# A change to a kernel

A Trainium2 kernel in raw Bass. Each change is traced through the code before it is run; then its result is given, and at the end why.

## The inputs

From the reference program:

~~~python
D_MODEL = 1024
BATCH = 1
SEQ = 256
DEPTH = 2
DEC_BATCH = 8
DEC_SEQ = 4
PAST_LEN = 2048
PAGE_SIZE = 128
A_WIDTH = D_MODEL
A_GROUPS = 8
A_GROUP_DIM = A_WIDTH // A_GROUPS
A_CHUNK = 128
R_HEADS = 4
R_QK_DIM = D_MODEL // R_HEADS
R_V_DIM = 2 * R_QK_DIM
R_QK_WIDTH = R_HEADS * R_QK_DIM
R_V_WIDTH = R_HEADS * R_V_DIM
R_CHUNK = 128
ROPE_BASE = 10000.0
IN_COLS = 2 * A_WIDTH + 2 * R_QK_WIDTH + 2 * R_V_WIDTH + 2 * D_MODEL
N_GROUPS = 4
EXPERTS_PER_GROUP = 8
N_EXPERTS = N_GROUPS * EXPERTS_PER_GROUP
TOP_K = 2
EXPERT_DIM = 256
EPS = 1e-6
kernel_name = "hybrid_gmlp_retention_hmoe_decode_step"
_drawn_inputs = setup_inputs
def setup_inputs(seed: int = 0) -> dict:
    key = jax.random.key(seed)
    ks = jax.random.split(key, 24)
    nrm = jax.random.normal
    D = D_MODEL
    f32 = jnp.float32
    return {
        "x_prompt": nrm(ks[0], (BATCH, SEQ, D), f32),
        "x_sample": nrm(ks[1], (DEC_BATCH, DEC_SEQ, D), f32),
        "state_ret": 0.05 * nrm(ks[2], (DEPTH, DEC_BATCH, R_HEADS, R_QK_DIM, R_V_DIM), f32),
        "c_prompt": nrm(ks[3], (BATCH, D), f32),
        "c_sample": nrm(ks[4], (DEC_BATCH, D), f32),
        "w_mod": 0.5 * D ** -0.5 * nrm(ks[5], (DEPTH, D, 6 * D), f32),
        "b_mod": 0.02 * nrm(ks[6], (DEPTH, 6 * D), f32),
        "norm1_g": 1.0 + 0.02 * nrm(ks[7], (DEPTH, D), f32),
        "w_in": D ** -0.5 * nrm(ks[8], (DEPTH, D, IN_COLS), f32),
        "ln_v_g": 1.0 + 0.02 * nrm(ks[9], (DEPTH, A_WIDTH), f32),
        "ln_v_b": 0.02 * nrm(ks[10], (DEPTH, A_WIDTH), f32),
        "w_s": A_CHUNK ** -0.5 * nrm(ks[11], (DEPTH, A_GROUPS, A_CHUNK, A_CHUNK), f32),
        "b_s": 1.0 + 0.02 * nrm(ks[12], (DEPTH, A_GROUPS, A_CHUNK), f32),
        "w_a_out": A_WIDTH ** -0.5 * nrm(ks[13], (DEPTH, A_WIDTH, D), f32),
        "w_b_out": R_V_WIDTH ** -0.5 * nrm(ks[14], (DEPTH, R_V_WIDTH, D), f32),
        "w_o": D ** -0.5 * nrm(ks[15], (DEPTH, D, D), f32),
        "norm2_g": 1.0 + 0.02 * nrm(ks[16], (DEPTH, D), f32),
        "w_router_group": D ** -0.5 * nrm(ks[17], (DEPTH, D, N_GROUPS), f32),
        "b_router_group": 0.01 * nrm(ks[18], (DEPTH, N_GROUPS), f32),
        "w_router_expert": D ** -0.5 * nrm(ks[19], (DEPTH, D, N_EXPERTS), f32),
        "b_router_expert": 0.01 * nrm(ks[20], (DEPTH, N_EXPERTS), f32),
        "w_gate": D ** -0.5 * nrm(ks[21], (DEPTH, N_EXPERTS, D, EXPERT_DIM), f32),
        "w_up": D ** -0.5 * nrm(ks[22], (DEPTH, N_EXPERTS, D, EXPERT_DIM), f32),
        "w_down": EXPERT_DIM ** -0.5 * nrm(ks[23], (DEPTH, N_EXPERTS, EXPERT_DIM, D), f32),
        "final_g": 1.0 + 0.02 * nrm(jax.random.fold_in(key, 99), (D,), f32),
    }
def setup_inputs(seed=0):
    import zlib
    import numpy as np
    out = dict(_drawn_inputs(seed))
    spreads = {}
    factors = {'ln_v_g': 2.761,
     'ln_v_b': 2.86,
     'b_s': 7.474,
     'norm2_g': 3.329,
     'b_router_group': 8.0,
     'b_router_expert': 6.963,
     'final_g': 2.856}
    for name, (base, spread) in spreads.items():
        noise = np.random.default_rng([zlib.crc32(name.encode()), seed]).standard_normal(out[name].shape)
        drawn = base * np.exp(spread * noise) if base else spread * noise
        out[name] = __import__('jax').numpy.asarray(drawn.astype(out[name].dtype))
    for name, factor in factors.items():
        out[name] = (out[name] * factor).astype(out[name].dtype)
    return out
~~~

## The kernel

This version passes the check below. Parts that the changes do not touch are left out, as marked.

~~~python
import math
from contextlib import ExitStack
import numpy as np
import concourse.bass as bass
from concourse import mybir
D = 1024
SEQ = 256
DEPTH = 2
NB, NT = 8, 4
NS = NB * NT
TOK = SEQ + NS
PAST = 2048
P = 128
KT = D // P
HEADS, DK, DV = 4, 256, 512
QKW, VW = HEADS * DK, HEADS * DV
GROUPS, PER_GROUP, FE = 4, 8, 256
NE = GROUPS * PER_GROUP
ROWS = 1 + NB
EPS = 1e-6
SLOT = 4096
RING = 4
# ... lines 23 to 31 stand in the diff
SLOT_STEPS = (
# ... lines 33 to 37 left out
TOKEN_SLOTS = len(SLOT_STEPS)
# ... lines 39 to 45 stand in the diff
        + [("va", "p0"), ("mod", (0, 1)), ("va", "p1"), ("mod", (0, 3)), ("va", "s"), ("fold", "start"), ("scale", "high"), ("affine", "high")]
# ... lines 47 to 53 left out
    late = [("mod", (l, i)) for i in (range(4, MODS) if l == 0 else range(AHEAD, 10))]
    columns = [(kind, i) for kind in ("q", "k") for i in range(2)] + [("vr", i) for i in range(4)]
    spread = []
    for n, step in enumerate(columns):
# ... lines 58 to 60 left out
    retention = (
        [("kts", 0), ("scs", 0), ("kt", 0), ("sc", 0)]
        + [("gr", 0), ("st", 0), ("gr", 1), ("st", 1), ("gr", 2), ("st", 2), ("gr", 3), ("st", 3)]
# ... lines 64 to 76 stand in the diff
LAST_MODS = [[("mod", (1, i)) for i in range(4, AHEAD)], []]
# ... lines 78 to 88 left out
RIDE = P + NS
SEVEN_KINDS = ("u", "ga", "a", "q", "k", "vr", "gr")
# ... lines 91 to 97 stand in the diff
    kind, i = step
    if seven(step):
# ... lines 100 to 111 stand in the diff
        return ["y0"]
    if kind == "y":
        return ["y1"]
# ... lines 115 to 125 stand in the diff
        return ["lg"]
    return ["t"]
# ... lines 128 to 138 left out
for _l in range(DEPTH):
    if _l == 0:
        use((0, "ss1"), YBANK)
    for _s in STEPS[_l]:
# ... lines 143 to 146 left out
        for _t in tiles_of(_s, _l):
# ... lines 148 to 152 left out
        if _s[0] == "mod" or _s[0] == "fold" and waiting is not None and FOLD_OF[waiting[1][1]][0:2] == (_l, _s[1]):
            use_fold(YBANK if _s in (("fold", "next"), ("fold", "gate")) else None)
# ... lines 155 to 163 stand in the diff
                use((_l, _s, "modp"), _n)
# ... lines 165 to 169 left out
LOADS, LAST_TILE = [], {}
for _l in range(DEPTH):
    for _s in STEPS[_l]:
        kind, i = _s
# ... lines 174 to 176 left out
        elif _s == ("va", "p0"):
            LOADS.append((_l, ("v", 0)))
            LAST_TILE[_l, ("v", 0)] = (_l, ("v", 0), "s")
# ... lines 180 to 186 stand in the diff
            LAST_TILE[_l, ("pair", _p, _q)] = (_l, ("pair", _p), "gu" if _q < 2 else "y1")
    for _s in LAST_MODS[_l]:
        LOADS.append((_l, _s))
        LAST_TILE[_l, _s] = (_l, _s, "modp")
# ... lines 191 to 202 left out
    l, step = key
# ... lines 204 to 209 left out
CONSTS = {}
# ... lines 211 to 224 left out
PARAMS = {}
# ... lines 226 to 239 left out
        at, width = CONSTS[name]
# ... lines 241 to 248 left out
    half = DK // 2
# ... lines 250 to 284 left out
QK_AT = 0
MERGED_AT = QK_AT + 2 * KT * TOK
VV_AT = MERGED_AT + KT * TOK
SG_AT = VV_AT + 2 * VW + DV
# ... lines 289 to 295 left out
SAMPLES = slice(SEQ, TOK)
TTILES = ((0, P), (1, P), (2, NS))
def build(nc, stream, consts, params, x_in, c_in, gfin, y_out, state_out, state_sample_out, v_out):
    f32, i32 = mybir.dt.float32, mybir.dt.int32
    ALU, ACT, AX = mybir.AluOpType, mybir.ActivationFunctionType, mybir.AxisListType
    with ExitStack() as ctx:
        def sb(name, shape, dt=f32):
            return ctx.enter_context(nc.sbuf_tensor(name, shape, dt))
        def sem(name):
            return ctx.enter_context(nc.semaphore(name))
# ... lines 306 to 309 left out
        hT = sb("hT", [P, KT, TOK])
# ... lines 311 to 317 left out
        work = sb("work", [P, WORK])
        rope = sb("rope", [P, 2, TOK])
# ... lines 320 to 330 left out
        offi = sb("offi", [1, NE], i32)
# ... lines 332 to 337 stand in the diff
            return cst[:, at:at + width]
        def R(name):
            at, width = PARAMS[name]
            return prm[:, at:at + width]
        def cut(ap, *shape):
            if len(shape) == 1:
                return ap
            names = "abc"[:len(shape)]
            return ap.rearrange(f"p ({' '.join(names)}) -> p {' '.join(names)}", **dict(zip(names, shape)))
        def W(at, *shape):
            return cut(work[:, at:at + int(np.prod(shape))], *shape)
        qT = W(QK_AT, KT, TOK)
        kT = W(QK_AT + KT * TOK, KT, TOK)
        bT = W(QK_AT, 2 * KT, TOK)
        merged = W(MERGED_AT, KT, TOK)
# ... lines 353 to 357 left out
        sgb = cut(ovd[:, :], KT, TOK)
# ... lines 359 to 383 left out
        def quarters(step):
            if step[0] == "b":
                return cut(kzm_flat[:, 0:RIDE], 1, RIDE), cut(kzm_flat[:, RIDE:RIDE + P], 1, P), cut(kzm_flat[:, RIDE + P:RIDE + 2 * P], 1, P)
            at = (SG_AT if step[0] in ("q", "k") else QK_AT) + 6 * RIDE
            return W(at, 2, RIDE), W(at + 2 * RIDE, 2, P), W(at + 4 * RIDE, 2, P)
        def turned():
            return W(SG_AT + 12 * RIDE, 2, RIDE), W(SG_AT + 14 * RIDE, 2, RIDE)
        place = [0]
        def X(*shape):
            at = place[0]
            place[0] += int(np.prod(shape))
# ... lines 395 to 402 stand in the diff
        ot1, ot2 = W(place[0], NOVER, NE), W(place[0] + NOVER * NE, NOVER, NE)
# ... lines 404 to 408 left out
        yslot = X(D)
        first_xs = cut(yslot, KT, P)
        part = X(TOK)
        diag = cut(prm[:, bs_at:bs_at + 3 * 4 * P], 3 * 4, P)
        over_hid = cut(ovd[:, 2 * D:2 * D + 4 * 64], 4, 64)
        xs.append(W(place[0], KT, P))
        prod, ein, e2, oh8, oh8b = X(3, NE), X(3, 8), X(3, 8), X(3, 8), X(3, 8)
        g4, g4b, eg, col = X(3, 4), X(3, 4), X(3, 4), X(16, 3)
        oh12, cnt, slots, picked = X(2, 3, NE), X(3, NE), X(3, NE), X(3, NE)
        oh1, oh2 = oh12[:, 0, :, :], oh12[:, 1, :, :]
        diff, nbb, nn = X(NE), X(P), X(P)
# ... lines 420 to 425 stand in the diff
# ... lines 426 to 432 left out
        params_loaded = [sem(f"params_loaded{l}") for l in range(DEPTH)]
# ... lines 434 to 459 left out
        exp_in = sem("exp_in")
        exp_out = sem("exp_out")
        counts_ready = sem("counts_ready")
        offsets_ready = sem("offsets_ready")
# ... lines 464 to 470 stand in the diff
# ... lines 471 to 478 left out
        def bank(key):
            return TILES[key][0]
        def wait_reads(eng, keys, free=None):
            least = {}
            for key in keys:
                b, u = TILES[key]
                least[b] = max(least.get(b, 0), u + 1)
            if free is not None:
                b, u = TILES[free]
                least[b] = max(least.get(b, 0), u)
            for b, value in least.items():
                if value > 0:
                    eng.wait_ge(acc_free[b], value)
        def wait_free(pe, key, reads=()):
            wait_reads(pe, reads, free=key)
            return ps[bank(key)]
        def wait_made(eng, key):
            b, u = TILES[key]
            eng.wait_ge(acc_ready[b], u + 1)
            return ps[b]
        def made(ins, key):
            ins.then_inc(acc_ready[bank(key)], 1)
        def taken(ins, key):
            ins.then_inc(acc_free[bank(key)], 1)
# ... lines 503 to 513 left out
        def parts_of(step):
            kind, i = step
            if kind == "v":
                return [cut(vn[:, tt, i * 512 + n * 2 * P:i * 512 + n * 2 * P + 2 * P], 2, P) for tt, n in ((1, 0), (1, 1), (0, 1), (0, 0))]
            if kind in ("vr", "gr"):
                heads = (vr if kind == "vr" else sg).rearrange("p t (h d) -> p t h d", h=HEADS)
                return [heads[:, tt, 2 * n:2 * n + 2, i * P:i * P + P] for tt, n in ((1, 0), (1, 1), (0, 1), (0, 0))]
            if kind == "b":
                return [merged[:, 2 * i + n:2 * i + n + 1, t] for t, n in ((RIGHT, 0), (RIGHT, 1), (LEFT, 1), (LEFT, 0))]
            dst = uT if kind == "u" else merged
            return [dst[:, 4 * i + 2 * n:4 * i + 2 * n + 2, t] for t, n in ((RIGHT, 0), (RIGHT, 1), (LEFT, 1), (LEFT, 0))]
# ... lines 525 to 527 left out
        def tiles(l, step, names):
            return [(l, step, name) for name in names]
# ... lines 530 to 537 left out
        def _(sp):
# ... lines 539 to 555 left out
            for n in range(RING, len(LOADS)):
                if n == RING + 1:
                    load_half(first_v, 1)
                if n == RING + 2:
                    sp.dma_start(cst[:, CFIRST:CW], consts[:, CFIRST:CW]).then_inc(rest_loaded, 16)
# ... lines 561 to 566 stand in the diff
                    sp.wait_ge(half_read, before[0] * PAIRS + before[1][1] + 1)
                else:
                    wait_made(sp, LAST_TILE[before])
                if HALVED[n]:
                    load_half(n, 0)
                    if HALVED[n - RING] and before[1][2] < 2:
                        wait_made(sp, LAST_TILE[before])
# ... lines 574 to 582 left out
        def _(pool):
# ... lines 584 to 593 left out
                pool.tensor_tensor(rstd[:, m:m + 1], rstd[:, m:m + 1], C("half"), ALU.pow).then_inc(rstd_ready, 1)
            for l in range(DEPTH):
# ... lines 596 to 606 left out
                for step in STEPS[l]:
# ... lines 608 to 634 left out
                    elif kind == "o":
                        for f in range(max(1, 4 * i), min(4 * i + 4, KT - 1)):
                            pool.wait_ge(square_ready, norm_of(l, 2) * KT + f + 1)
# ... lines 638 to 643 stand in the diff
                    pool.dma_start(prm[:, 0:PFIRST], params[l + 1, :, 0:PFIRST]).then_inc(head_next, 16)
# ... lines 645 to 651 stand in the diff
                        dn = pool.value_load(otab[0:1, 1, bass.ds(n, 1)], min_val=0, max_val=LAYER_SLOTS - 1)
# ... lines 653 to 655 left out
                        pool.dma_start(ovw, row(stream, l * LAYER_SLOTS + gu)).then_inc(over_gu_loaded, 16)
                        pool.wait_ge(over_down_made, o + 1)
                        pool.dma_start(ovd[:, 0:2 * D], halves[bass.ds(l * LAYER_SLOTS + dn, 1), bass.ds(half, 1), :, :].rearrange("s q p w -> (s q p) w")).then_inc(over_down_loaded, 16)
            pool.wait_ge(v_stored, 16 * DEPTH)
# ... lines 660 to 663 left out
        def _(pe):
            pending = []
            def mm(out, lhsT, rhs, start, stop, **k):
                return nc.tensor.matmul(out, lhsT, rhs, start=start, stop=stop, **k)
            def transposed(out, in_, ident):
                return mm(out, in_, ident, True, True, is_transpose=True)
            def slot(l, key):
                n = LOAD_AT[l, key]
                pe.wait_ge(slot_loaded[n % RING], 16 * (n // RING + 1))
                return ring[n % RING]
# ... lines 674 to 676 left out
            def ss(m, key, f):
# ... lines 678 to 680 left out
# ... lines 681 to 694 stand in the diff
                w = cut(slot(l, ("v", 0))[:, :], KT, 512)
                m = norm_of(l, 1)
                out = wait_free(pe, key) if ks.start == 0 else ps[bank(key)]
# ... lines 698 to 775 left out
            def mod_product(l, step):
                w = cut(slot(l, step)[:, :], KT, 512)
                out = wait_free(pe, (l, step, "modp"))
                for half in range(2):
                    for j in range(4):
                        last = mm(out[32 * j:32 * j + 32, :], cT[:, 2 * j + half, :], w[:, 2 * j + half, :],
                                  half == 0, half == 1, skip_group_check=True)
# ... lines 783 to 799 stand in the diff
# ... lines 800 to 804 left out
            for l in range(DEPTH):
                for step in STEPS[l]:
# ... lines 807 to 833 left out
                    elif kind in ("u", "ga", "q", "k"):
                        if l == 0 and step == ("u", 0):
# ... lines 836 to 848 stand in the diff
# ... lines 849 to 951 left out
                    elif kind == "logits":
# ... lines 953 to 956 left out
                        for k in range(KT):
                            pe.wait_ge(affine_ready, m * KT + k + 1)
# ... lines 959 to 980 stand in the diff
                        for _ in range(i):
                            mm(ps[YBANK][:, P:P + SEQ], ones[:, :], xT[:, 0, 0:SEQ], True, True)
                    elif kind == "place":
                        pe.wait_ge(counts_ready, l * 3 + 1)
# ... lines 985 to 994 left out
# ... lines 995 to 1013 stand in the diff
                    out = wait_free(pe, (l, pair, "gu"))
                    w = [cut(slot(l, ("pair", p, q))[:, :], KT, 512) for q in range(2)]
                    for k in range(KT):
# ... lines 1017 to 1020 left out
                        for q in range(2):
                            last = mm(out[64 * q:64 * q + 64, :], xs_of(p)[:, k, CAP * q:CAP * q + CAP], w[q][:, k, :],
# ... lines 1023 to 1029 stand in the diff
                            made(mm(cut(out[:, 0:4 * rows], 4, rows), ones[0:rows, :], diag[0:rows, 4 * tt:4 * tt + 4, 0:rows], True, True), (l, pair, f"bc{tt}"))
                        pe.wait_ge(tables_ready, l + 1)
# ... lines 1032 to 1038 stand in the diff
                                pe.wait_ge(over_gu_loaded, o * 16 + 16)
# ... lines 1040 to 1062 left out
                        wait_reads(pe, tiles(l, ("pair", p - 1), ("y0", "y1")))
# ... lines 1064 to 1083 left out
                wait_reads(pe, tiles(l, ("pair", PAIRS - 1), ("y0", "y1")))
# ... lines 1085 to 1095 left out
        def _(act):
            def apply(out, in_, func, **k):
                return act.activation(out, in_, func, **k)
# ... lines 1099 to 1102 left out
            def store_final(l, h):
                wait_reads(act, tiles(l, ("f", h), ("f0", "f1")))
                act.dma_start(row(state_out, l * HEADS + h), rf[:, h % 2, :, :].rearrange("p d e -> p (d e)")).then_inc(rf_stored, 16)
# ... lines 1106 to 1139 left out
# ... lines 1140 to 1148 stand in the diff
                    last = apply(xs_of(p)[:, :, CAP * q:CAP * q + CAP], hg[:, :, bass.ds(at[q], CAP)], ACT.Copy)
                last.then_inc(xs_ready, 1)
# ... lines 1151 to 1154 left out
            for l in range(DEPTH):
                n_var = 3
                for step in STEPS[l]:
# ... lines 1158 to 1179 left out
                    elif kind == "v":
                        for tt in range(2):
                            out = wait_made(act, (l, step, f"p{tt}"))
# ... lines 1183 to 1189 left out
                        bend(l, step, parts_of(step), ACT.Gelu_apprx_tanh)
# ... lines 1191 to 1201 stand in the diff
                            act.wait_ge(v_stored, l * 16 + 16)
# ... lines 1203 to 1222 left out
                    elif kind in ("r1", "y"):
# ... lines 1224 to 1231 left out
                        rows = sg[:, c, i * DV:i * DV + DV]
                        apply(rows, rows, ACT.Copy, scale=rstd[:, n_var % 2:n_var % 2 + 1]).then_inc(b_ready, 1)
                        n_var += 1
                    elif kind == "fout":
                        for dt in range(2):
# ... lines 1237 to 1245 stand in the diff
                        store_state(l, NB - 1)
                        wait_reads(act, [(l, "ysample")])
                        act.wait_ge(rstd_ready, l * VARS + n_var + 1)
                        apply(sgs, sgs, ACT.Copy, scale=rstd[:, n_var % 2:n_var % 2 + 1]).then_inc(b_ready, 1)
# ... lines 1250 to 1265 left out
                    elif kind == "logits":
                        out = wait_made(act, (l, step, "lg"))
                        apply(lgs[0:36, 0:2, :], cut(out[0:36, 0:SEQ], 2, P), ACT.Identity, bias=R("br")[0:36, :])
# ... lines 1269 to 1281 stand in the diff
                            if n == 0:
# ... lines 1283 to 1302 stand in the diff
                        act.wait_ge(tables_ready, l + 1)
# ... lines 1304 to 1310 stand in the diff
                                act.wait_ge(over_gu_made, o + 1)
                                apply(xs[0][:, :, :], hg[:, :, bass.ds(at, OCAP)], ACT.Copy).then_inc(over_xs_ready, 1)
                                act.wait_ge(over_gu_made, o + 2)
                                silu_gate(ps[2][:, :], over_hid, 4).then_inc(over_hidden, 1)
                                act.wait_ge(over_hidden, o * TURNS + 4)
                                apply(hidT[:, :], ps[3][:, 0:2 * P], ACT.Copy).then_inc(over_hidden, 1)
                                act.wait_ge(over_down_made, o + 2)
                                apply(yslot[:, 0:512], ps[4][:, :], ACT.Copy).then_inc(over_hidden, 1)
# ... lines 1319 to 1337 left out
        def _(dve):
            def settle():
                dve.drain()
# ... lines 1341 to 1457 left out
            def gated_add(out, gate, f, key, n):
                dve.scalar_tensor_tensor(xT[:, f, 0:SEQ], out[:, 0:SEQ], gate[:, f, 0:1], xT[:, f, 0:SEQ], ALU.mult, ALU.add)
                part_s = rope[:, 0, f % 2 * NS:f % 2 * NS + NS]
# ... lines 1461 to 1475 stand in the diff
# ... lines 1476 to 1503 left out
            def choose(l):
# ... lines 1505 to 1528 left out
                dve.tensor_tensor(above, pick12[:, 0, :, :], pick12[:, 1, :, :], ALU.add).then_inc(counts_ready, 1)
                dve.tensor_tensor(delta, m2, m1, ALU.subtract).then_inc(exp_in, 1)
            def places(l):
# ... lines 1532 to 1535 left out
# ... lines 1536 to 1542 stand in the diff
# ... lines 1543 to 1548 left out
                dve.tensor_copy(nbb[0:NE, :], diff[0:NE, 2:3].broadcast_to([NE, P])).then_inc(counts_ready, 1)
# ... lines 1550 to 1558 left out
# ... lines 1559 to 1565 stand in the diff
# ... lines 1566 to 1623 left out
            for l in range(DEPTH):
                n_var = 3
                for step in STEPS[l]:
# ... lines 1627 to 1796 left out
                    elif kind == "bt" and i % 2 == 1:
# ... lines 1798 to 1817 stand in the diff
# ... lines 1818 to 1842 left out
                    taken(dve.tensor_tensor(hid[:, :, :], hid[:, :, :], up, ALU.mult), (l, pair, "gu"))
                    if p == 0:
                        wait_reads(dve, tiles(l, pair, ("bc0", "bc1", "bc2")))
# ... lines 1846 to 1878 left out
                    taken(dve.tensor_copy(yslot[:, 512:1024], out[:, :]), (l, pair, "y1"))
# ... lines 1880 to 1903 left out
    def feature_major(x):
        return np.ascontiguousarray(x.reshape(-1, KT, P).transpose(2, 1, 0))
# ... lines 1906 to 1909 left out
    starts, at = {}, 0
# ... lines 1911 to 1914 left out
        for (kind, i), n in SLOT_OF.items():
# ... lines 1916 to 1992 left out
~~~

## The check

Each version is built for the chip and then run in the instruction-level simulator with its race detector on. The run must end, and the outputs must be finite and agree with the reference within bounds. A version can fail by a data race, a semaphore race, a deadlock, NaN or inf, wrong values, a read of memory that it has not written, or a refusal by the build. The simulator fills memory that was never written with NaN and refuses most reads of bytes that still belong to an earlier tile.

## Change 1, to the kernel above

~~~diff
--- before.py
+++ after.py
@@ -23,9 +23,8 @@
 CAP = 64
 OCAP = 128
 PACK = 2 * TOK
-HEAD = TOK + CAP
-TAIL = PACK - HEAD
 HGW = PACK + OCAP
+SORTED = -(-PACK // P)
 PAIRS = NE // 2
 NOVER = (2 * TOK) // (CAP + 1)
 MODS = 12
@@ -39,7 +38,7 @@
 MOE_SLOTS = NE // 2 * 3
 LAYER_SLOTS = TOKEN_SLOTS + MOE_SLOTS
 AHEAD = 6
-LATE_FINAL = [(2,), (2, 3)]
+LATE_FINAL = [(2, 3), (2, 3)]
 def layer_steps(l):
     early = (
         [("mod", (0, 0)), ("mod", (0, 2)), ("fold", "first"), ("scale", "low"), ("affine", "low")]
@@ -64,13 +63,14 @@
         + [("r1", 0), ("gb", 0), ("st", 4), ("y", 0), ("f", 0), ("fout", 0), ("kt", 1), ("sc", 1), ("st", 5), ("r1", 1), ("y", 1), ("f", 1), ("fout", 1)]
         + [("kt", 2), ("sc", 2), ("st", 6), ("r1", 2), ("y", 2), ("kt", 3), ("sc", 3), ("st", 7), ("r1", 3), ("y", 3)] + ([] if 3 in LATE_FINAL[l] else [("f", 3), ("fout", 3)])
         + [("ysum", 0), ("gb", 1), ("bts", 0)] + [("bt", i) for i in range(8)]
-        + [("b", i) for i in range(4)]
+        + [("gc", 1)] + [("b", i) for i in range(4)]
     )
     ahead = [("mod", (1, i)) for i in range(4)] if l == 0 else [("mod", (1, 10)), ("mod", (1, 11)), ("f", 3), ("busy", 6)]
     group = ("fold", "next" if l == 0 else "gate")
     route = (
         [("ssq", 2), ("o", 0), ("o", 1), ahead[0], ("rstd", 2), ahead[1], ("f", 2), ("affine", 2), ("fout", 2), ("logits", 0), ("htok", 0)]
-        + [ahead[2]] + ([("busy", 3)] if l == 0 else [("fout", 3)]) + [("place", 0), ahead[3], ("gather", 0), ("offsets", 0), group]
+        + [ahead[2]] + ([("busy", 3)] if l == 0 else [("fout", 3)]) + [("place", 0), ahead[3]] + ([("f", 3), ("fout", 3)] if l == 0 else [])
+        + [("gather", 0), ("offsets", 0), group]
     )
     return begin + gmlp + spread + retention + route
 STEPS = [layer_steps(l) for l in range(DEPTH)]
@@ -91,7 +91,7 @@
 SEVEN_TILES = ["m1", "m3", "c11", "m5", "m6", "m7", "m4"]
 def seven(step):
     kind, i = step
-    return kind in SEVEN_KINDS or kind in ("v", "b") and i >= 1
+    return kind in SEVEN_KINDS or kind == "b" or step == ("v", 1)
 SEVEN_AT = {s: n for n, s in enumerate((l, s) for l in range(DEPTH) for s in STEPS[l] if seven(s))}
 BENT_AT = {s: n for n, s in enumerate((l, s) for l in range(DEPTH) for s in STEPS[l] if seven(s) and s[0] in ("v", "u", "ga", "gr"))}
 def tiles_of(step, l):
@@ -100,12 +100,14 @@
         return (["s"] if kind in ("v", "vr", "gr") else []) + SEVEN_TILES
     if kind in ("v", "vr", "gr"):
         return ["p0", "p1", "s"]
-    if kind in ("u", "ga", "a", "q", "k", "gb", "o"):
+    if step == ("gb", 1):
+        return ["c0", "c1"]
+    if kind == "gc":
+        return ["c2", "c3"]
+    if kind in ("gb", "o"):
         return ["c0", "c1", "c2", "c3"]
     if kind == "mod":
         return ["modp"]
-    if kind == "b":
-        return ["c0", "c1"]
     if kind == "st":
         return [f"{dt}{h}" for dt in range(2) for h in range(HEADS)]
     if kind == "r1":
@@ -115,11 +117,11 @@
     if kind == "f":
         return ["f0", "f1"]
     if kind == "htok":
-        return ["lgt"] + [f"h{j}" for j in range(5)]
+        return ["lgt"] + [f"h{j}" for j in range(6)]
     if kind == "place":
         return ["pos", "cnt"]
     if kind == "gather":
-        return [f"g{k}" for k in range(KT // 2)] + ["ob"] + [f"g{k}" for k in range(KT // 2, KT)]
+        return ["ob"] + [f"s{t}{half}" for t in range(SORTED) for half in range(2)]
     if kind in ("va", "ysum", "offsets", "ssq", "scale", "affine", "fold", "rstd", "busy", "fout"):
         return []
     if kind == "logits":
@@ -155,9 +157,8 @@
         if _s[0] == "mod":
             waiting = (_l, _s)
     for _p in range(PAIRS):
-        early = [(f"g{k}", 3 + k) for k in range(4)] if _p == 0 else []
         late = [("bc0", 2), ("bc1", 1), ("bc2", 3)] if _p == 0 else []
-        for _t, _b in early + [("gu", _p % 2)] + late + [("t", 2), ("y0", 3), ("y1", 4)]:
+        for _t, _b in [("gu", _p % 2)] + late + [("t", 2), ("y0", 3), ("y1", 4)]:
             use((_l, ("pair", _p), _t), _b)
         if _p == PAIRS - 1:
             for _n, _s in enumerate(LAST_MODS[_l]):
@@ -180,7 +181,7 @@
         elif _s in SLOT_OF and (_l, _s) not in LOADS:
             LOADS.append((_l, _s))
             if kind != "st":
-                LAST_TILE[_l, _s] = (_l, _s, tiles_of(_s, _l)[-1])
+                LAST_TILE[_l, _s] = (_l, ("gc", 1), "c3") if _s == ("gb", 1) else (_l, _s, tiles_of(_s, _l)[-1])
     for _p in range(PAIRS):
         for _q in range(3):
             LOADS.append((_l, ("pair", _p, _q)))
@@ -332,6 +333,8 @@
         gfs = sb("gfs", [P, KT])
         ovd = sb("ovd", [P, KT * TOK])
         slotcol = sb("slotcol_now", [P, 1])
+        packed_rows = sb("packed_rows", [P, 2 * 3], i32)
+        sorted_rows = [nc.dram_tensor(f"sorted_rows{l}", (PACK, D), f32).ap() for l in range(DEPTH)]
         ps = [ctx.enter_context(nc.psum_tensor(f"ps{b}", [P, 512], f32)) for b in range(8)]
         def C(name):
             at, width = CONSTS[name]
@@ -395,8 +398,7 @@
             return W(at, *shape)
         xs = [W(0, KT, P)]
         ovw = work[:, KT * P:KT * P + SLOT]
-        psel = X(3, PACK)
-        htok = X(3, D)
+        htok = W(KT * P + D, 3, D)
         place[0] = KT * P + SLOT
         square = {1: W(place[0], KT, TOK), 2: W(SG_AT, KT, TOK)}
         hg = X(KT, HGW)
@@ -420,6 +422,7 @@
         otf, obe, rowoff, vals, packed = X(4, NOVER), X(3, NE), X(NE), X(3, 4), X(2, 3)
         lgs = X(3, P)
         assert place[0] <= WORK
+        sorted_tiles = [yslot, W(0, D), W(D, D), ovd[:, 0:D], ovd[:, D:2 * D]]
         slot_loaded = [sem(f"slot_loaded{r}") for r in range(RING)]
         rest_of_slot = [sem(f"rest_of_slot{r}") for r in range(RING)]
         half_read = sem("half_read")
@@ -464,7 +467,9 @@
         xs_ready = sem("xs_ready")
         over_xs_ready = sem("over_xs_ready")
         tables_ready = sem("tables_ready")
-        sel_ready = sem("sel_ready")
+        packed_ready = sem("packed_ready")
+        sorted_stored = sem("sorted_stored")
+        sorted_loaded = [sem(f"sorted_loaded{t}") for t in range(SORTED)]
         pt_ready = sem("pt_ready")
         silu_ready = sem("silu_ready")
         over_gu_loaded = sem("over_gu_loaded")
@@ -561,6 +566,12 @@
                     sp.dma_start(gfs[:, :], gfin).then_inc(rest_loaded, 16)
                     sp.dma_start(prm[:, PFIRST:PW], params[0, :, PFIRST:PW]).then_inc(params_loaded[0], 16)
                 before = LOADS[n - RING]
+                if LOADS[n][1] == ("pair", 1, 1):
+                    layer = LOADS[n][0]
+                    sp.wait_ge(sorted_stored, (layer + 1) * 16 * 6)
+                    for t in range(SORTED):
+                        rows = min(P, PACK - t * P)
+                        sp.dma_start(sorted_tiles[t][0:rows, :], sorted_rows[layer][t * P:t * P + rows, :]).then_inc(sorted_loaded[t], 16)
                 if before in STATE_TURN:
                     sp.wait_ge(state_stored[n % RING], 16 * STATE_TURN[before])
                 elif HALVED[n] and HALVED[n - RING] and before[1][2] < 2:
@@ -638,6 +649,14 @@
                             if f > 1:
                                 pool.drain()
                             pool.tensor_tensor(square[2][:, 0, :], square[2][:, 0, :], square[2][:, f, :], ALU.add).then_inc(sum_ready, 1)
+                    elif kind == "place":
+                        pool.wait_ge(packed_ready, l + 1)
+                        wait_reads(pool, tiles(l, ("htok", 0), [f"h{j}" for j in range(6)]))
+                        for tt, rows in TTILES:
+                            for choice in range(2):
+                                rows_of = packed_rows[0:rows, 3 * choice + tt:3 * choice + tt + 1]
+                                pool.indirect_dma_start(sorted_rows[l], bass.IndirectOffsetOnAxis(ap=rows_of, axis=0),
+                                                        htok[0:rows, tt, :], None).then_inc(sorted_stored, 16)
                 assert n_var == VARS
                 pool.wait_ge(tables_ready, l + 1)
                 if l + 1 < DEPTH:
@@ -645,7 +664,8 @@
                 first = pool.value_load(novi[0:1, 0:1], min_val=0, max_val=DEPTH * NOVER)
                 number = pool.value_load(novi[0:1, 1:2], min_val=0, max_val=NOVER)
                 with pool.If(number > 0):
-                    wait_made(pool, (l, ("pair", 0), f"g{KT // 2 - 1}"))
+                    pool.wait_ge(sorted_stored, (l + 1) * 16 * 6)
+                    wait_made(pool, (l, ("gather", 0), f"s{SORTED - 1}1"))
                     with pool.Fori(0, number) as n:
                         o = first + n
                         gu = pool.value_load(otab[0:1, 0, bass.ds(n, 1)], min_val=0, max_val=LAYER_SLOTS - 1)
@@ -681,14 +701,15 @@
                 last = mm(ps[bank(key)][:, 0:TOK], ones[:, :], square[2 - (m + 1) % 2][:, f, :], f == 0, f == KT - 1)
                 if f == KT - 1:
                     made(last, key)
-            def feature_major(l, step, act, k_tiles=KT, cols=4, reads=(), merged_waits=False):
-                w = cut(slot(l, step)[:, :], k_tiles, cols * P)
-                for c in range(cols):
-                    out = wait_free(pe, (l, step, f"c{c}"), reads if c == 0 else ())
-                    for k in range(k_tiles):
+            def feature_major(l, step, act, columns=range(4), merged_waits=False):
+                held = ("gb", 1) if step[0] == "gc" else step
+                w = cut(slot(l, held)[:, :], KT, 4 * P)
+                for c in columns:
+                    out = wait_free(pe, (l, step, f"c{c}"))
+                    for k in range(KT):
                         if merged_waits and c == 0 and k in (0, 6):
                             pe.wait_ge(merged_ready, 2 * l + (1 if k == 0 else 2))
-                        last = mm(out[:, 0:TOK], w[:, k, c * P:c * P + P], act[:, k, :], k == 0, k == k_tiles - 1)
+                        last = mm(out[:, 0:TOK], w[:, k, c * P:c * P + P], act[:, k, :], k == 0, k == KT - 1)
                     made(last, (l, step, f"c{c}"))
             def first_v(l, name, ks=range(KT)):
                 key = (l, ("v", 0), name)
@@ -783,17 +804,6 @@
                 made(last, (l, step, "modp"))
                 fold_pending()
                 pending.append((l, step))
-            def gather(keys, four, cols, at):
-                for k in range(4 * four, 4 * four + 4):
-                    out = wait_free(pe, keys[k % 4]) if at == 0 else ps[bank(keys[k % 4])]
-                    for tt in range(2):
-                        mm(out[:, at:at + cols.stop - cols.start], htok[:, tt, k * P:k * P + P], psel[:, tt, cols], tt == 0, False, skip_group_check=True)
-                for k in range(4 * four, 4 * four + 4):
-                    rows = slice(32 * (k % 4), 32 * (k % 4) + 32)
-                    out = ps[bank(keys[k % 4])][:, at:at + cols.stop - cols.start]
-                    last = mm(out, htok[rows, 2, four * P:four * P + P], psel[rows, 2, cols], False, True, skip_group_check=True)
-                    if at + 2 * (cols.stop - cols.start) > 512:
-                        made(last, keys[k % 4])
             def scatter(l, p, fts):
                 for ft in fts:
                     key = (l, ("pair", p), f"c{ft}")
@@ -836,13 +846,15 @@
                             pe.wait_ge(rest_loaded, 32)
                         feature_seven(l, step, hT, sums_h, 1)
                     elif kind == "gb":
-                        feature_major(l, step, hT)
+                        feature_major(l, step, hT, range(4) if i == 0 else range(2))
+                    elif kind == "gc":
+                        feature_major(l, step, hT, range(2, 4))
                     elif kind == "a":
                         wait_reads(pe, [(l, (m, n), "t") for m in ("mix", "mixs") for n in range(4)])
                         feature_seven(l, step, uT, sums_u, 2)
-                    elif step == ("b", 0):
-                        feature_major(l, step, bT, 2 * KT, 2, reads=[(l, ("bts", 0), "t")] + [(l, ("bt", n), "t") for n in range(8)])
                     elif kind == "b":
+                        if i == 0:
+                            wait_reads(pe, [(l, ("bts", 0), "t")] + [(l, ("bt", n), "t") for n in range(8)])
                         feature_seven(l, step, bT, sums_b, 3)
                     elif kind == "o":
                         feature_major(l, step, merged, merged_waits=i == 0)
@@ -959,22 +971,17 @@
                             last = mm(out[0:36, 0:TOK], wr[:, k, :], hT[:, k, :], k == 0, k == KT - 1)
                         made(last, (l, step, "lg"))
                     elif kind == "htok":
-                        for j in range(5):
+                        for j in range(6):
                             if j == 1:
                                 out = wait_free(pe, (l, step, "lgt"), [(l, ("logits", 0), "lg")])
                                 for tt in range(3):
                                     last = transposed(out[:, tt * 64:tt * 64 + 36], lgs[0:36, tt, :], C("ident")[0:36, 0:36])
                                 made(last, (l, step, "lgt"))
                             out = wait_free(pe, (l, step, f"h{j}"))
-                            if j < 4:
-                                tt, half = j // 2, j % 2
-                                for kk in range(4):
-                                    last = transposed(out[:, kk * P:kk * P + P], hT[:, 4 * half + kk, tt * P:tt * P + P], C("ident"))
-                            else:
-                                for half in range(2):
-                                    for kk in range(4):
-                                        last = mm(out[32 * kk:32 * kk + 32, half * P:half * P + P], hT[:, 4 * half + kk, SAMPLES], C("ident"),
-                                                  True, True, skip_group_check=True)
+                            tt, half = j // 2, j % 2
+                            rows = TTILES[tt][1]
+                            for kk in range(4):
+                                last = transposed(out[0:rows, kk * P:kk * P + P], hT[:, 4 * half + kk, tt * P:tt * P + rows], C("ident"))
                             made(last, (l, step, f"h{j}"))
                     elif kind == "busy":
                         wait_reads(pe, [(l, "ss2")])
@@ -995,19 +1002,21 @@
                         mm(out[0:NE, 0:1], cnt[:, 1, :], ones[:, 0:1], False, False)
                         made(mm(out[0:NE, 0:1], cnt[0:NS, 2, :], ones[0:NS, 0:1], False, True), (l, step, "cnt"))
                     elif kind == "gather":
-                        pe.wait_ge(sel_ready, l * 2 + 1)
-                        for four in range(2):
-                            if four == 1:
-                                pe.wait_ge(counts_ready, l * 3 + 2)
-                                out = wait_free(pe, (l, step, "ob"))
-                                mm(out[:, 0:NE], nn[0:NE, :], C("tri")[0:NE, 0:NE], True, True)
-                                mm(out[:, NE:2 * NE], nbb[0:NE, :], C("tri")[0:NE, 0:NE], True, True)
-                                made(mm(out[:, 2 * NE:3 * NE], nbb[0:NE, :], C("tri_incl")[0:NE, 0:NE], True, True), (l, step, "ob"))
-                            else:
-                                wait_reads(pe, tiles(l, ("htok", 0), [f"h{j}" for j in range(5)]))
-                            gather(tiles(l, step, [f"g{k}" for k in range(4 * four, 4 * four + 4)]), four, slice(0, HEAD), 0)
-                        pe.wait_ge(sel_ready, l * 2 + 2)
-                        gather(tiles(l, ("pair", 0), [f"g{n}" for n in range(4)]), 0, slice(HEAD, PACK), 0)
+                        pe.wait_ge(counts_ready, l * 3 + 2)
+                        out = wait_free(pe, (l, step, "ob"))
+                        mm(out[:, 0:NE], nn[0:NE, :], C("tri")[0:NE, 0:NE], True, True)
+                        mm(out[:, NE:2 * NE], nbb[0:NE, :], C("tri")[0:NE, 0:NE], True, True)
+                        made(mm(out[:, 2 * NE:3 * NE], nbb[0:NE, :], C("tri_incl")[0:NE, 0:NE], True, True), (l, step, "ob"))
+                        for t in range(SORTED):
+                            rows = min(P, PACK - t * P)
+                            pe.wait_ge(sorted_loaded[t], (l + 1) * 16)
+                            for half in range(2):
+                                key = (l, step, f"s{t}{half}")
+                                out = wait_free(pe, key)
+                                for c in range(4):
+                                    f = 4 * half + c
+                                    last = transposed(out[:, c * P:c * P + rows], sorted_tiles[t][0:rows, f * P:f * P + P], C("ident")[0:rows, 0:rows])
+                                made(last, key)
                 for p in range(PAIRS):
                     pair = ("pair", p)
                     pe.wait_ge(xs_ready, l * PAIRS + p + 1)
@@ -1023,7 +1032,6 @@
                                       k == 0, k == KT - 1, skip_group_check=True)
                     made(last, (l, pair, "gu"))
                     if p == 0:
-                        gather(tiles(l, pair, [f"g{n}" for n in range(4)]), 1, slice(HEAD, PACK), TAIL)
                         pe.wait_ge(counts_ready, l * 3 + 3)
                         for tt, rows in TTILES:
                             out = wait_free(pe, (l, pair, f"bc{tt}"))
@@ -1032,7 +1040,7 @@
                         first = pe.value_load(novi[0:1, 0:1], min_val=0, max_val=DEPTH * NOVER)
                         number = pe.value_load(novi[0:1, 1:2], min_val=0, max_val=NOVER)
                         with pe.If(number > 0):
-                            wait_reads(pe, tiles(l, pair, [f"g{n}" for n in range(KT // 2)] + ["bc0", "bc1", "bc2"]))
+                            wait_reads(pe, tiles(l, ("gather", 0), tiles_of(("gather", 0), l)) + tiles(l, pair, ["bc0", "bc1", "bc2"]))
                             with pe.Fori(0, number) as n:
                                 o = first + n
                                 pe.wait_ge(over_sum_taken, o * KT + 1)
@@ -1140,9 +1148,9 @@
             def windows(l, p):
                 if p == 0:
                     act.wait_ge(offsets_ready, l + 1)
-                    wait_reads(act, tiles(l, ("gather", 0), [f"g{k}" for k in range(KT)]))
+                    wait_reads(act, tiles(l, ("gather", 0), [f"s{t}{half}" for t in range(3) for half in range(2)]))
                 if p == 1:
-                    wait_reads(act, tiles(l, ("pair", 0), [f"g{k}" for k in range(KT // 2)]))
+                    wait_reads(act, tiles(l, ("gather", 0), [f"s{t}{half}" for t in range(3, SORTED) for half in range(2)]))
                     act.wait_ge(tables_ready, l + 1)
                 at = [act.value_load(offi[0:1, 2 * p + q:2 * p + q + 1], min_val=0, max_val=PACK) for q in range(2)]
                 for q in range(2):
@@ -1191,11 +1199,11 @@
                     elif kind == "ga":
                         first_partial(l, step)
                         bend(l, step, parts_of(step), ACT.Sigmoid)
-                    elif kind == "gb":
-                        for c in range(4):
-                            out = wait_made(act, (l, step, f"c{c}"))
-                            taken(apply(sgb[:, 4 * i + c, :], out[:, 0:TOK], ACT.Sigmoid), (l, step, f"c{c}"))
-                    elif kind in ("a", "q", "k") or kind == "b" and i >= 1:
+                    elif kind in ("gb", "gc"):
+                        for name in tiles_of(step, l):
+                            out = wait_made(act, (l, step, name))
+                            taken(apply(sgb[:, 4 * i + int(name[1]), :], out[:, 0:TOK], ACT.Sigmoid), (l, step, name))
+                    elif kind in ("a", "q", "k", "b"):
                         first_partial(l, step)
                     elif kind == "vr":
                         if i == 0:
@@ -1237,9 +1245,8 @@
                             key = (l, ("f", i), f"f{dt}")
                             out = wait_made(act, key)
                             taken(apply(rf[:, i % 2, dt, :], out[:, :], ACT.Copy), key)
-                    elif kind == "place":
-                        for h in LATE_FINAL[l]:
-                            store_final(l, h)
+                        if i in LATE_FINAL[l]:
+                            store_final(l, i)
                     elif kind == "ysum":
                         if 3 not in LATE_FINAL[l]:
                             store_final(l, 3)
@@ -1269,13 +1276,11 @@
                         copies = cut(out[0:36, SAMPLES], 1, NS).broadcast_to([36, 4, NS])
                         taken(apply(cut(lgs[0:36, 2, :], 4, NS), copies, ACT.Identity, bias=R("br")[0:36, :]), (l, step, "lg"))
                     elif kind == "htok":
-                        for j in range(5):
+                        for j in range(6):
                             out = wait_made(act, (l, step, f"h{j}"))
-                            if j < 4:
-                                tt, half = j // 2, j % 2
-                                taken(apply(htok[:, tt, half * 512:half * 512 + 512], out[:, :], ACT.Copy), (l, step, f"h{j}"))
-                            else:
-                                taken(apply(htok[:, 2, 0:2 * P], out[:, 0:2 * P], ACT.Copy), (l, step, f"h{j}"))
+                            tt, half = j // 2, j % 2
+                            rows = TTILES[tt][1]
+                            taken(apply(htok[0:rows, tt, half * 512:half * 512 + 512], out[0:rows, :], ACT.Copy), (l, step, f"h{j}"))
                     elif kind == "gather":
                         for n in range(2):
                             act.wait_ge(exp_in, l * 2 + n + 1)
@@ -1283,20 +1288,19 @@
                                 apply(eg, g4, ACT.Exp).then_inc(exp_out, 1)
                             else:
                                 apply(col[:, 8, :], col[:, 7, :], ACT.Exp).then_inc(exp_out, 1)
-                        for k in range(KT):
-                            out = wait_made(act, (l, step, f"g{k}"))
-                            taken(apply(hg[:, k, 0:HEAD], out[:, 0:HEAD], ACT.Copy), (l, step, f"g{k}"))
-                        windows(l, 0)
+                        for t in range(SORTED):
+                            rows = min(P, PACK - t * P)
+                            if t == 3:
+                                windows(l, 0)
+                            for half in range(2):
+                                out = wait_made(act, (l, step, f"s{t}{half}"))
+                                taken(apply(hg[:, 4 * half:4 * half + 4, t * P:t * P + rows], cut(out[:, :], 4, P)[:, :, 0:rows], ACT.Copy), (l, step, f"s{t}{half}"))
                 assert n_var == VARS
                 for p in range(PAIRS):
                     pair = ("pair", p)
                     out = wait_made(act, (l, pair, "gu"))
                     silu_gate(out[:, :], hid[:, :, :], 4).then_inc(silu_ready, 1)
                     if p == 0:
-                        for n in range(4):
-                            out = wait_made(act, (l, pair, f"g{n}"))
-                            both = hg.rearrange("p (h f) s -> p h f s", h=2)[:, :, n, HEAD:PACK]
-                            taken(apply(both, cut(out[:, 0:2 * TAIL], 2, TAIL), ACT.Copy), (l, pair, f"g{n}"))
                         for tt, rows in TTILES:
                             out = wait_made(act, (l, pair, f"bc{tt}"))
                             taken(apply(rows4[:, :, tt * P:tt * P + rows], cut(out[:, 0:4 * rows], 4, rows), ACT.Copy), (l, pair, f"bc{tt}"))
@@ -1304,7 +1308,7 @@
                         first = act.value_load(novi[0:1, 0:1], min_val=0, max_val=DEPTH * NOVER)
                         number = act.value_load(novi[0:1, 1:2], min_val=0, max_val=NOVER)
                         with act.If(number > 0):
-                            wait_reads(act, tiles(l, pair, [f"g{k}" for k in range(KT // 2)]))
+                            wait_reads(act, tiles(l, ("gather", 0), [f"s{t}{half}" for t in range(3, SORTED) for half in range(2)]))
                             with act.Fori(0, number) as n:
                                 o = first + n
                                 at = act.value_load(otab[0:1, 3, bass.ds(n, 1)], min_val=0, max_val=PACK)
@@ -1461,15 +1465,6 @@
                 taken(dve.tensor_tensor(cut(part_s, NB, NT), cut(out[:, SAMPLES], NB, NT), of_rows(gate[:, f:f + 1, :])[:, 0, :, :], ALU.mult), key)
                 settle()
                 dve.tensor_tensor(xT[:, f, SAMPLES], xT[:, f, SAMPLES], part_s, ALU.add).then_inc(x_ready, 1)
-            def build_sel(l):
-                for cols in (slice(0, HEAD), slice(HEAD, PACK)):
-                    for tt in range(3):
-                        dve.tensor_scalar(psel[:, tt, cols], C("iota")[:, cols], packed[:, 0, tt:tt + 1], None, ALU.is_equal)
-                    settle()
-                    for tt in range(3):
-                        sel = psel[:, tt, cols]
-                        last = dve.scalar_tensor_tensor(sel, C("iota")[:, cols], packed[:, 1, tt:tt + 1], sel, ALU.is_equal, ALU.add)
-                    last.then_inc(sel_ready, 1)
             def build_pt(buf):
                 dve.scalar_tensor_tensor(part, rows4[:, 0, :], slotcol[:, :], rows4[:, 2, :], ALU.is_equal, ALU.mult)
                 dve.scalar_tensor_tensor(pt[:, buf, :], rows4[:, 1, :], slotcol[:, :], rows4[:, 3, :], ALU.is_equal, ALU.mult)
@@ -1536,7 +1531,7 @@
                 settle()
                 dve.tensor_reduce(packed, pick12, op=ALU.add, axis=AX.X)
                 settle()
-                build_sel(l)
+                dve.tensor_copy(cut(packed_rows[:, :], 2, 3), packed).then_inc(packed_ready, 1)
                 taken(dve.tensor_copy(prod, cut(out[:, 0:3 * NE], 3, NE)), key)
                 key = (l, ("place", 0), "cnt")
                 out = wait_made(dve, key)
@@ -1559,7 +1554,7 @@
                 dve.tensor_tensor(vals[:, :, 2], den, gw, ALU.mult)
                 settle()
                 dve.tensor_tensor(vals[:, :, 3], vals[:, :, 2], ex, ALU.mult)
-                wait_made(dve, (l, ("htok", 0), "h4"))
+                wait_made(dve, (l, ("htok", 0), "h5"))
                 dve.memset(hT[:, :, :], 0.0)
                 dve.memset(hg[:, :, PACK:HGW], 0.0)
             def offsets(l):
@@ -1798,20 +1793,15 @@
                         out = wait_made(dve, (l, step, "t"))
                         tt, q = i // 4, i % 4
                         taken(dve.tensor_copy(bT[:, 4 * q:4 * q + 4, tt * P:tt * P + P], cut(out[:, :], 4, P)), (l, step, "t"))
-                    elif step == ("b", 0):
+                    elif kind == "gc":
                         wait_reads(dve, [(l, ("bts", 0), "t")] + [(l, ("bt", n), "t") for n in range(8)])
                         token_sums(bT, sums_b)
-                        for c in range(2):
-                            if c == 0:
-                                wait_reads(dve, [(l, ("gb", s), f"c{cc}") for s in range(2) for cc in range(4)])
-                            out = wait_made(dve, (l, step, f"c{c}"))
-                            dve.tensor_tensor(rope[:, c, :], out[:, 0:TOK], sgb[:, c, :], ALU.mult)
-                            settle()
-                            taken(dve.tensor_tensor(merged[:, c, :], merged[:, c, :], rope[:, c, :], ALU.add), (l, step, f"c{c}"))
                     elif kind == "b":
                         turn_weights(l, step)
                         f = 2 * i
-                        sums, gated = quarters(step), parts_of(step)
+                        sums = quarters(step)
+                        if i == 0:
+                            wait_reads(dve, tiles(l, ("gb", 0), ("c0", "c1", "c2", "c3")) + tiles(l, ("gb", 1), ("c0", "c1")) + tiles(l, ("gc", 1), ("c2", "c3")))
                         wait_made(dve, (l, step, "c11"))
                         taken(dve.tensor_tensor(rope[:, 0:1, RIGHT], sgb[:, f:f + 1, RIGHT], out_of(l, step, "c11"), ALU.mult), (l, step, "c11"))
                         join(l, step, *sums)
~~~

### Trace

1. Hunks in order.
   - `HEAD`/`TAIL` go and `SORTED` = ceil(576/128) = 5.
   - `LATE_FINAL[0]` gains 3. The step `("gc", 1)` takes `c2`,`c3` of `("gb", 1)`. Layer 0's f3/fout3 move behind `place` and mod (1,3).
   - `b0` becomes a seven-product step.
   - `htok` has six `h` tiles, `gather` has `ob` plus `s00`..`s41`, and the pair 0 `g` tiles go. `LAST_TILE` of gb1 is gc `c3`.
   - New: `packed_rows`, DRAM `sorted_rows`, and `sorted_tiles` over `yslot`, `work[0:2048]` and `ovd[0:2048]`. `psel` goes and `htok` moves to `work[2048:5120]`.
   - Semaphores `packed_ready`, `sorted_stored` and five `sorted_loaded` replace `sel_ready`.
   - SP reloads, Pool scatters, PE transposes, ACT copies into `hg`, `store_final` moves into `fout`, and DVE drops `build_sel`.

2. Gate split. gc follows bts and bt0..7, none of which the printed lines show loading a slot. With gb1 at load n, b0..b2 are n+1..n+3, and b3 is the first load to wait for gc `c3`. PE makes that before b0, so the ring does not close on itself. ACT writes `sgb[:, 4 * i + int(name[1]), :]`: gb1 gives rows 4,5 and gc gives 6,7, so all eight rows are written. At b0, DVE waits for the reads of gb0 c0..c3, gb1 c0,c1 and gc c2,c3, so it reads no stale gate.

3. b0 as seven products. It needs `sums_b` and the turned weights. `sums_b` lies at SG_AT, over `sg`, which the bt transposes read. DVE's gc branch first waits for the bts and bt frees, then computes `token_sums`; `turn_weights` for b0 comes after that in DVE order. PE waits for the same frees before `feature_seven`. `SEVEN_AT` is built from `seven`, so its counts include b0 twice (once per layer). `quarters(("b",0))` uses the same `kzm_flat` columns as b1..b3. Late f2 and layer 1's f3 already ran after such writes, so f does not depend on those columns surviving.

4. Token rows. j runs 0..5. For j=0, tt=0 and rows=128. For j=3, tt=1, half=1. For j=5, tt=2, rows=32, `out[0:32, kk*128...]` from `hT[:, 4+kk, 256:288]`, a [128,32] source transposed to [32,128] with a full identity. The shapes fit. ACT writes all 1024 columns of `htok[0:32, 2]`, and the scatter reads exactly 32 rows. `htok` overlaps `merged` at 4608..5120. Its last readers are the o matmuls, earlier on PE than h0, and matmuls complete in program order, so `wait_made` closes that.

5. Scatter. `packed_rows` is [P, 2, 3] as `3 * choice + tt`, copied from `packed` [2,3], and the DVE cast is exact for small integers. Pool waits for `packed_ready` ≥ l+1 and for the ACT copies of h0..h5. The six DMAs write 2*(128+128+32) = 576 rows, equal to PACK. Do indices repeat within one DMA? One choice of distinct tokens has distinct packed positions, since `pos` counts for each the choices sorted before it. The Trainium skill's DMA page demands exactly that uniqueness. The six writes are mutually unordered but land on disjoint rows, provided the checker uses actual addresses. The int32 offsets and the GpSimd issuer are legal for an indirect DMA.

6. Read after write through DRAM. SP waits `sorted_stored` ≥ 96 in layer 0 and 192 in layer 1. Six DMAs share the semaphore, but only their full sum is awaited, and nothing of layer 1 can be issued before layer 0's sum is consumed. The DMA page says only the full increment means landed data. Each reload has its own semaphore, 16 then 32.

7. Is there a cycle through SP? The reload stands before the load of pair (1,1), whose `before` is pair (0,0), and it is issued ahead of that wait. The previous load, pair (1,0), waits for the last token slot: mod (1,3) in layer 0, (1,11) in layer 1. Both are on PE before `gather`. Everything needed for `place` has been loaded by then. PE's s00 waits on SP, Pool, DVE and the htok copies, none of which waits on gather. ACT stops at t==3 for `offsets_ready`; that needs `ob`, which PE makes before s00, so no loop appears.

8. Overwrites by the reload. `ovd` held `sgb`, last read by DVE in b3, which precedes DVE's `packed_ready`. `work[0:2048]` held `bT`, last read by PE before o. `htok` begins at 2048, just past `W(D, D)`. `yslot` receives `first_xs` only in `windows(l, 0)`, after s00..s21 are freed. `xs[0]` comes later still. The overflow DMA into `ovw` (1024..5120) waits for `sorted_stored` and for s41 made, which covers both htok's scatter reads and the transposes of tiles 2 to 4.

9. `hg` contents. t=4 has 64 rows; `cut(out, 4, P)[:, :, 0:64]` fills 512..575, so 0..575 are complete. Pair 0's windows at t==3 have columns 0..383. Expert 1 starts at 288 at most, ending at 352. `windows(l, 1)` waits for the s3 and s4 tiles.

10. The moved f3 in layer 0. `hg` spans 5120..10752 and the value region 6912..11520, so DVE's `memset(hg[:, :, PACK:HGW], 0.0)` can strike head 3: row 4's tail is 8512..8640. PE runs f3 after `place`, so the pos and cnt waits no longer order it. Does anything else? The memset follows `vals[:, :, 3]`, which multiplies by `ex`. ACT makes the exponentials in `gather`, after fout3 has waited for f3's tiles on ACT's FIFO. If `ex` is `col[:, 8, :]`, DVE must have waited for `exp_out`, so f3's reads are over; that wait is in left-out lines. Other writes of `places`, such as `prod`, `nbb` and `vals`, lie behind `hg`, `yslot` and `part`, whose exact offsets are partly left out.

11. Does the reload race with f3? It is not ordered behind f3. It touches 0..2047, `ovd` and `yslot`. `yslot` starts above 10752 plus buffers declared in left-out lines. Those include tables such as `rows4`, but the gap to 11520 cannot be proved from print. f's left operand is also not printed.

12. `store_final` in fout. ACT waits for its own f0,f1 frees, then issues the store. ACT's waits on `rf_stored` are in left-out lines. A wait for stores 0 and 1 that fout2 already passed would stay unambiguous, but the printed lines do not settle it. The following layer's counts see the same four stores.

13. Weighing. No printed line gives a certain fault. Values, ring order and slot reuse all close. What remains is f3's late reads against the reload, the `rf_stored` order and the treatment of six unordered scatters; each would be a race. The riskiest new access is the reload into reused SBUF, closed by `sp.wait_ge(sorted_stored, (layer + 1) * 16 * 6)`. The forecast is a pass, with a data race as the main alternative.

Verdict before the run: it passes the check (chance of passing: 69 in 100).

### Result

The version passed the check.

## Why change 1 passed

A near version failed with a data race:

~~~text
RaceCondition: Single-core race (core 0)
WRITE(work) without proper synchronization with prior op READ(work) which is Activation instruction #191, but this WRITE is only synchronized with Activation instructions through #185. The current op is SDMA packets on HWDGE queue of SP (qSPDynamicHW) engines 0,1,2,3,4,5,6,7,8,9,10,11,12,13,14,15 (#73 on engine 0).
Prior Instruction I-8906 : ACT Activation wait:S[exp_in]>=1 out=[dt.float32@work_set+14520:[[16128, 128], [1, 12]]] in=[dt.float32@work_set+14496:[[16128, 128], [1, 12]], 0, 1, 0] func=ActivationFunctionType.Exp  update:S[exp_out]++1
[cut]
~~~

From that version to this one:

~~~diff
--- before.py
+++ after.py
@@ -414,6 +414,5 @@
         diag = cut(prm[:, bs_at:bs_at + 3 * 4 * P], 3 * 4, P)
         over_hid = cut(ovd[:, 2 * D:2 * D + 4 * 64], 4, 64)
-        xs1_at = place[0]
-        xs.append(W(xs1_at, KT, P))
+        xs.append(W(place[0], KT, P))
         prod, ein, e2, oh8, oh8b = X(3, NE), X(3, 8), X(3, 8), X(3, 8), X(3, 8)
         g4, g4b, eg, col = X(3, 4), X(3, 4), X(3, 4), X(16, 3)
@@ -424,6 +423,5 @@
         lgs = X(3, P)
         assert place[0] <= WORK
-        after_tables = KT * P + SLOT + KT * HGW + 2 * NOVER * NE
-        sorted_tiles = [yslot, W(0, D), W(D, D), W(after_tables, D), W(xs1_at, D)]
+        sorted_tiles = [yslot, W(0, D), W(D, D), ovd[:, 0:D], ovd[:, D:2 * D]]
         slot_loaded = [sem(f"slot_loaded{r}") for r in range(RING)]
         rest_of_slot = [sem(f"rest_of_slot{r}") for r in range(RING)]
~~~

The place most open to breakage is the reload of sorted rows into reused SBUF. SP issues it after `sp.wait_ge(sorted_stored, (layer + 1) * 16 * 6)`. That wait reaches back, through Pool, to DVE's `packed_ready` and ACT's copies of `h0`..`h5`, but not to the ACT exponentials issued later in `gather`.

In the near version `sorted_tiles[4]` is `W(xs1_at, D)`. The five buffers from `prod` to `oh8b`, then `g4`, `g4b` and `eg`, are laid from the same start, because `W` does not advance `place`. `g4` lies 96 + 4*24 = 192 elements in. The message's read at 14496 therefore puts `xs1_at` at 14304 and `eg` at 14520, as printed. Tile 4 spans 14304..15328. `yslot` (12992..14016), `W(0, D)` and `W(D, D)` (0..2048) and `W(after_tables, D)` (11264..12288) miss 14496, so by elimination the SP write is tile 4. Its order reaches ACT only through #185, while the `Exp` is #191.

Here tiles 3 and 4 are `ovd[:, 0:D]` and `ovd[:, D:2 * D]`. `ovd` held the gates, and DVE's last gate read, in b3, precedes `packed_ready` in DVE order. The deciding rule is in the message: a write must be synchronised with the prior read of those bytes, and a wait reaching an earlier ACT instruction does not cover a later one.

The trace in hindsight. Step 8 decided it: it went through the reload destinations, named the last readers of `ovd` and `work[0:2048]`, and closed `ovd` with b3 before `packed_ready`. Step 8 gives `yslot` only its later user; its earlier holder, `square[2]` at 11520..13824, overlaps it and goes unmentioned. The chain through `sum_ready`, `affine` and `htok` likely orders that.

Steps 10 and 12 rested on left-out lines (the `exp_out` and `rf_stored` waits), and step 11 left a gap open. The message's addresses put `yslot` at 12992, above 11520, so it misses the value region. The pass settles for the checker the doubts about f3 against the reload, the moved stores and the six scatters with no order among them; it settles nothing on the chip.

To carry over. When a DMA is given reused SBUF as its destination, list every small buffer laid over that range and check that the DMA's wait chain reaches each one's last reader and last writer, not merely an earlier instruction of the same engine.
